# A change to a kernel

A Trainium2 kernel in Tile for eight cores. Each change is traced through the code before it is run; then its result is given, and at the end why.

## The inputs

From the reference program:

~~~python
D_MODEL = 1024
BATCH = 1
SEQ = 1024
DEPTH = 1
DEC_BATCH = 1
DEC_SEQ = 512
PAST_LEN = 128
D_S5 = D_MODEL // 2
S5_GROUP = 16
S5_GROUPS = D_S5 // S5_GROUP
S5_STATE = 64
N_DIR = 2
D_CONV = D_MODEL // 2
CONV_WIDTH = 3
N_MEM = 256
XATTN_HEADS = 4
XATTN_HEAD_DIM = D_MODEL // XATTN_HEADS
D_FF = -(-8 * D_MODEL // (3 * 256)) * 256
N_GATES = 2
D_IN = D_S5 + 3 * D_CONV + N_GATES * D_MODEL
EPS = 1e-6
DT_MIN = 1e-3
DT_MAX = 1e-1
kernel_name = "hybrid_s5_shortconv_memxattn_encoder"
~~~

The reference program's inputs, by name, type and shape, before any split over the cores:

~~~text
x_prompt: bfloat16 [1, 1024, 1024]
x_sample: bfloat16 [1, 512, 1024]
mem_prompt: bfloat16 [1, 256, 1024]
mem_sample: bfloat16 [1, 256, 1024]
norm_mix_g: bfloat16 [1, 1024]
w_in: bfloat16 [1, 1024, 4096]
b_gate: bfloat16 [1, 2048]
s5_a_re: bfloat16 [1, 2, 32, 64]
s5_a_im: bfloat16 [1, 2, 32, 64]
s5_log_dt: bfloat16 [1, 2, 32]
s5_b_re: bfloat16 [1, 2, 32, 64, 16]
s5_b_im: bfloat16 [1, 2, 32, 64, 16]
s5_c_re: bfloat16 [1, 2, 32, 16, 64]
s5_c_im: bfloat16 [1, 2, 32, 16, 64]
s5_d: bfloat16 [1, 512]
w_glu_a: bfloat16 [1, 512, 1024]
w_glu_b: bfloat16 [1, 512, 1024]
conv_w: bfloat16 [1, 3, 512]
w_conv_out: bfloat16 [1, 512, 1024]
w_o: bfloat16 [1, 1024, 1024]
norm_xattn_g: bfloat16 [1, 1024]
norm_mem_g: bfloat16 [1, 1024]
w_q: bfloat16 [1, 1024, 1024]
w_kv: bfloat16 [1, 1024, 2048]
w_xo: bfloat16 [1, 1024, 1024]
norm_ffn_g: bfloat16 [1, 1024]
w_gate_up: bfloat16 [1, 1024, 5632]
w_down: bfloat16 [1, 2816, 1024]
norm_final_g: bfloat16 [1024]
~~~

## The kernel

This version passes the check below.

~~~python
import math
import ml_dtypes
import numpy as np
import concourse.bass as bass
from concourse import mybir
ALL = ("core_a", "core_b", "hbm")
F32 = mybir.dt.float32
BF16 = mybir.dt.bfloat16
FP16 = mybir.dt.float16
AF = mybir.ActivationFunctionType
ALU = mybir.AluOpType
EPS = 1e-6
GROUPS = [list(range(8))]
MAGIC = 12582912.0
TWO_PI = 6.283185
def input_shard_spec():
    return {
        "s5_a_re": (None, None, ALL, None),
        "s5_a_im": (None, None, ALL, None),
        "s5_log_dt": (None, None, ALL),
        "s5_b_re": (None, None, ALL, None, None),
        "s5_b_im": (None, None, ALL, None, None),
        "s5_c_re": (None, None, ALL, None, None),
        "s5_c_im": (None, None, ALL, None, None),
        "s5_d": (None, ALL),
    }
def _consts():
    ident = np.eye(128, dtype=np.float32)
    eg = np.zeros((128, 4, 240), np.float32)
    for g in range(4):
        for p in range(16):
            f = g * 16 + p
            eg[(f % 4) * 16 + f // 4, g, 112 + p] = 1.0
    sel = np.zeros((128, 24), np.float32)
    for j in range(16):
        sel[j, j] = 1.0
    for j in range(8):
        sel[32 + j, 16 + j] = 1.0
    ones = np.ones((128, 128), np.float32)
    cb = np.concatenate([4.0 * ident, eg.reshape(128, -1), sel, ones], axis=1)
    kk = np.zeros((8, 18), np.float32)
    for dg in range(8):
        for j in range(9):
            kk[dg, j] = j if dg < 4 else 8 - j
        for s in range(8):
            kk[dg, 9 + s] = 7 - s if dg < 4 else s
        kk[dg, 17] = 1
    kph = np.concatenate([np.arange(128), np.arange(64), np.arange(64), np.arange(128)]).astype(np.float32)
    m0 = (np.arange(128) < 64).astype(np.float32)
    cols = np.stack([m0, 1 - m0, -m0, m0 - 1, TWO_PI * (2 * m0 - 1), np.full(128, EPS)], 1)
    cf = np.concatenate([np.tile(kk.reshape(1, -1), (128, 1)), np.tile(kph[None], (128, 1)), cols], axis=1)
    hm = np.ones((8, 4), np.float32)
    hm[0, 0] = hm[0, 2] = 0
    hm[7, 1] = hm[7, 3] = 0
    return ident.astype(ml_dtypes.bfloat16), cb.astype(ml_dtypes.bfloat16), cf.astype(np.float32), hm
def kernel(tc, ins, outs):
    nc = tc.nc
    from contextlib import ExitStack
    with ExitStack() as st:
        st.enter_context(nc.allow_non_contiguous_dma(reason="small parameter loads"))
        st.enter_context(nc.allow_low_precision(reason="bf16 activations"))
        cst = st.enter_context(tc.tile_pool(name="cst", bufs=1))
        act = st.enter_context(tc.tile_pool(name="act", bufs=1))
        tmp = st.enter_context(tc.tile_pool(name="tmp", bufs=2))
        wring = st.enter_context(tc.tile_pool(name="wring", bufs=7))
        psp = st.enter_context(tc.tile_pool(name="psp", bufs=8, space=bass.MemoryType.PSUM))
        def psum(dt=F32):
            return psp.tile([128, 512] if dt == F32 else [128, 1024], dt, tag="ps", name="ps")
        rot = st.enter_context(tc.tile_pool(name="rot", bufs=5))
        class View:
            def __init__(self, ap):
                self.ap = ap
            def __getitem__(self, key):
                return self.ap[key]
        def shared(tag, shape, dt, cap):
            t = act.tile([128, cap], dt, tag=tag, name=tag)
            names = "abc"[: len(shape)]
            n = int(np.prod(shape))
            pat = f"p ({' '.join(names)}) -> p {' '.join(names)}"
            return View(t[:, 0:n].rearrange(pat, **dict(zip(names, shape))))
        def ring3(dt=BF16):
            t = rot.tile([128, 8, 192], BF16, tag="r3", name="r3")
            return t if dt == BF16 else View(t[:].bitcast(dt))
        V, S, G, P = nc.vector, nc.scalar, nc.gpsimd, nc.tensor
        pid = nc.sync.partition_id()
        idd = nc.inline_tensor(_consts()[0], name="id_const")
        cb_np, cf_np, hm_np = _consts()[1:]
        cbd = nc.inline_tensor(cb_np, name="cb_const")
        cfd = nc.inline_tensor(cf_np, name="cf_const")
        hmd = nc.inline_tensor(hm_np, name="hm_const")
        identt = cst.tile([128, 128], BF16, name="identt")
        cb = cst.tile([128, cb_np.shape[1]], BF16, name="cb")
        cf = cst.tile([128, cf_np.shape[1]], F32, name="cf")
        hm = cst.tile([4, 1], F32, name="hm")
        xt1 = act.tile([128, 1024], BF16, name="xt1")
        xt2 = act.tile([64, 1024], BF16, name="xt2")
        xt3 = act.tile([128, 1024], BF16, tag="xf0", name="xf0")
        prg = cst.tile([128, 128], BF16, name="prg")
        prm = cst.tile([128, 128], BF16, name="prm")
        ldc = cst.tile([128, 1], BF16, name="ldc")
        V.memset(prg[:], 0.0)
        V.memset(prm[:], 0.0)
        V.memset(xt3[:], 0.0)
        warm = cst.tile([128, 512], BF16, name="warm")
        V.memset(warm[:], 0.0)
        nhalf = cst.tile([128, 4], F32, name="nhalf")
        V.memset(nhalf[:], -0.5)
        ur = act.tile([128, 8, 192], BF16, name="ur")
        V.memset(ur[64:128].bitcast(F32), 0.0)
        ycr = act.tile([128, 8, 512], BF16, name="ycr")
        V.memset(ycr[:].bitcast(F32), 0.0)
        U = act.tile([128, 4, 256], BF16, name="U")
        V.memset(U[:, :, 192:256], 0.0)
        GCS = shared("gh", [8, 2, 256], BF16, 4224)
        V.memset(GCS[:, :, :, 192:256], 0.0)
        V.memset(GCS[:, 0:4, :, 0:1], 0.0)
        V.memset(GCS[:, 4:8, :, 191:192], 0.0)
        bblk = act.tile([128, 8, 240], BF16, name="bblk")
        V.memset(bblk[:].bitcast(F32), 0.0)
        qT = act.tile([128, 8, 192], BF16, name="qT")
        w_in = ins["w_in"][0].rearrange("(k p) m -> p k m", p=128)
        def wblock(src_ap, shape, after=None):
            n = int(np.prod(shape))
            assert n <= 4096
            t = wring.tile([128, 4096], BF16, tag="w", name="w")
            if after is not None:
                V.tensor_copy(t[0:1, 0:1], after)
            v = t[:, 0:n]
            v = v.rearrange("p (a b) -> p a b", a=shape[0])
            nc.sync.dma_start(out=v, in_=src_ap)
            return v
        brw = cst.tile([128, 2, 8, 16], BF16, name="brw")
        crw = cst.tile([128, 2, 2, 64], BF16, name="crw")
        for i, nm in enumerate(["s5_a_re", "s5_a_im"]):
            nc.scalar.dma_start(
                out=prm[i * 8 : i * 8 + 8, :].rearrange("r (h n) -> r h n", h=2),
                in_=ins[nm][0].rearrange("d g n -> (d g) n").unsqueeze(1).to_broadcast([8, 2, 64]),
            )
        G.dma_start(out=ldc[32:40, :], in_=ins["s5_log_dt"][0].rearrange("d (g o) -> (d g) o", o=1))
        G.dma_start(out=prm[40:56, :], in_=ins["b_gate"][0].rearrange("(k p) -> k p", p=128))
        G.dma_start(out=prm[56:68, :], in_=ins["conv_w"][0].rearrange("i (k p) -> (i k) p", p=128))
        G.dma_start(
            out=prm[68:72, :].rearrange("g (s p) -> g s p", s=8),
            in_=ins["s5_d"][0].rearrange("(g p) -> g p", p=16).unsqueeze(1).to_broadcast([4, 8, 16]),
        )
        for i, nm in enumerate(["s5_c_re", "s5_c_im"]):
            G.dma_start(
                out=crw[:, i],
                in_=ins[nm][0].rearrange("d g p n -> (d g p) n").unsqueeze(1).to_broadcast([128, 2, 64]),
            )
        for i, nm in enumerate(["s5_b_re", "s5_b_im"]):
            for h in range(2):
                G.dma_start(out=brw[h * 64 : h * 64 + 64, i], in_=ins[nm][0].rearrange("d g n p -> n (d g) p"))
        for i, nm in enumerate(["norm_xattn_g", "norm_mem_g", "norm_ffn_g", "norm_final_g"]):
            src = ins[nm] if nm == "norm_final_g" else ins[nm][0]
            G.dma_start(out=prg[8 + i * 8 : 16 + i * 8, :], in_=src.rearrange("(k p) -> k p", p=128))
        xp, xs = ins["x_prompt"][0], ins["x_sample"][0]
        nc.sync.dma_start(out=xt1[:], in_=xp[bass.ds(pid * 128, 128), :])
        nc.sync.dma_start(out=xt2[:], in_=xs[bass.ds(pid * 64, 64), :])
        nc.scalar.dma_start(out=identt[:], in_=idd[:, :])
        nc.scalar.dma_start(out=prg[0:8, :], in_=ins["norm_mix_g"][0].rearrange("(k p) -> k p", p=128))
        w_u = wblock(w_in[:, :, 0:512], (8, 512))
        nc.scalar.dma_start(out=cf[:], in_=cfd[:, :])
        nc.sync.dma_start(out=xt3[0:1, :], in_=xp[bass.ds((pid * 128 + 1023) % 1024, 1), :])
        nc.sync.dma_start(out=xt3[1:2, :], in_=xp[bass.ds((pid * 128 + 128) % 1024, 1), :])
        nc.sync.dma_start(out=xt3[2:3, :], in_=xs[bass.ds((pid * 64 + 511) % 512, 1), :])
        nc.sync.dma_start(out=xt3[3:4, :], in_=xs[bass.ds((pid * 64 + 64) % 512, 1), :])
        nc.sync.dma_start(out=hm[:], in_=hmd[bass.ds(pid, 1), :].rearrange("a p -> p a"))
        w_g2 = [wblock(w_in[:, :, 3072:3584], (8, 512))]
        w_g2.append(wblock(w_in[:, :, 3584:4096], (8, 512)))
        ident, ident4 = identt[:], cb[:, 0:128]
        eg = cb[:, 128:1088].rearrange("q (g c) -> q g c", g=4)
        sel24, ones = cb[:, 1088:1112], cb[:, 1112:1240]
        kk = cf[:, 0:144].rearrange("q (d k) -> q d k", d=8)
        kph = cf[:, 144:528].rearrange("q (d c) -> q d c", d=2)
        M0, M1, NM0, NM1, SG2PI, EPSC = (cf[:, 528 + i : 529 + i] for i in range(6))
        with tc.manual_schedule(engines={mybir.EngineType.PE}):
            pw_ = psum()
            for i in range(12):
                P.matmul(pw_[:], lhsT=warm[:, 0:128], rhs=warm[:], start=True, stop=True)
            I32 = mybir.dt.int32
            def rsq_dve(out, ss, w=1, n=1024):
                m = tmp.tile([128, 4], F32, tag="nm_", name="nm_")
                t = tmp.tile([128, 4], F32, tag="nt_", name="nt_")
                np_ = out.shape[0]
                mv, tv = m[0:np_, 0:w], t[0:np_, 0:w]
                V.tensor_scalar(mv, ss, 1.0 / n, EPS, ALU.mult, ALU.add)
                V.tensor_scalar(tv.bitcast(I32), mv.bitcast(I32), 1, None, ALU.arith_shift_right)
                V.tensor_scalar(out.bitcast(I32), tv.bitcast(I32), -1.0, float(0x5F3759DF), ALU.mult, ALU.add)
                for _ in range(3):
                    if w == 1:
                        V.scalar_tensor_tensor(tv, out, mv, out, ALU.mult, ALU.mult)
                    else:
                        V.tensor_tensor(tv, out, out, ALU.mult)
                        V.tensor_tensor(tv, tv, mv, ALU.mult)
                    V.tensor_scalar(tv, tv, -0.5, 1.5, ALU.mult, ALU.add)
                    V.tensor_tensor(out, out, tv, ALU.mult)
            def rsq(out, ss, n=1024):
                V.tensor_scalar(out, ss, 1.0 / n, EPS, ALU.mult, ALU.add)
                G.tensor_tensor(out, out, nhalf[0 : out.shape[0], 0 : out.shape[1]], ALU.pow)
            def square_sum(xt, rows, ss):
                sqj = tmp.tile([128, 1024], BF16, tag="sqj", name="sqj", bufs=1)
                S.activation(sqj[0:rows], xt, AF.Square, accum_out=ss)
            def norm_T(xt, rows, dst, g, rr=None, mask=None, act_half=False, on_act=False):
                if rr is None:
                    ss = tmp.tile([128, 1], F32, tag="ss", name="ss")
                    square_sum(xt, rows, ss[0:rows])
                    rt = tmp.tile([128, 1], F32, tag="rr", name="rr")
                    rr = rt[0:rows, 0:1]
                    rsq_dve(rr, ss[0:rows])
                if mask is not None:
                    V.tensor_tensor(rr[0:4], rr[0:4], mask, ALU.mult)
                dg_ = tmp.tile([128, 128], FP16, tag="dg_", name="dg_")
                if on_act:
                    S.mul(dg_[0:rows], ident[0:rows], rr)
                else:
                    V.tensor_scalar(dg_[0:rows], ident[0:rows], rr, None, ALU.mult)
                n = dst.shape[2]
                for q in range(2):
                    pt = psum()
                    for k in range(4):
                        P.matmul(pt[:, k * 128 : k * 128 + n], lhsT=xt[:, (q * 4 + k) * 128 : (q * 4 + k) * 128 + 128], rhs=dg_[0:rows, 0:n], start=True, stop=True)
                    pv = pt[:].rearrange("p (k t) -> p k t", k=4)[:, :, 0:n]
                    gs = g[:, q * 4 : q * 4 + 4]
                    if on_act or (act_half and q == 1):
                        for k in range(4):
                            S.activation(dst[:, q * 4 + k], pv[:, k], AF.Copy, scale=gs[:, k : k + 1])
                    else:
                        V.tensor_tensor(dst[:, q * 4 : q * 4 + 4], pv, gs.unsqueeze(2).to_broadcast([128, 4, n]), ALU.mult)
            gcol = cst.tile([128, 5, 8], F32, name="gcol")
            pc = psum(BF16)
            P.transpose(pc[:, 0:8], prg[0:8, :], ident[0:8, 0:8])
            pw_ = psum()
            for i in range(7):
                P.matmul(pw_[:], lhsT=warm[:, 0:128], rhs=warm[:], start=True, stop=True)
            V.tensor_copy(gcol[:, 0, :], pc[:, 0:8])
            xT = act.tile([128, 8, 196], FP16, name="xT")
            norm_T(xt1[:], 128, xT[:, :, 0:128], gcol[:, 0, :], act_half=True)
            norm_T(xt2[:], 64, xT[:, :, 128:192], gcol[:, 0, :])
            def mm(ps_ap, blk, m, rhs, kts=8):
                for k in range(kts):
                    P.matmul(ps_ap, lhsT=blk[:, k, m * 128 : m * 128 + 128], rhs=rhs[:, k, :], start=(k == 0), stop=(k == kts - 1))
            usb = act.tile([128, 4, 192], BF16, name="usb")
            wu4 = w_u.rearrange("p k (c t) -> p k t c", t=4)
            for tp in range(2):
                ps = psum()
                for i in range(2):
                    t = tp * 2 + i
                    for k in range(8):
                        P.matmul(ps[:, i * 192 : i * 192 + 192], lhsT=wu4[:, k, t], rhs=xT[:, k, 0:192], start=(k == 0), stop=(k == 7))
                v = ps[:, 0:384].rearrange("p (t c) -> p t c", t=2)
                for i in range(2):
                    o = usb[:, tp * 2 + i].rearrange("p (s c) -> p c s", s=8)
                    V.tensor_copy(o[:, 0:16, :], v[:, i, 0:128].rearrange("p (c s) -> p c s", s=8))
                    V.tensor_copy(o[:, 16:24, :], v[:, i, 128:192].rearrange("p (c s) -> p c s", s=8))
            with tc.collective(replica_groups=GROUPS, shared_outs=[ur[0:64]], sems=1, stream="s5") as cc:
                inc = cc.remote_dma_broadcast_einops(
                    ur[0:64], usb[:], remote_sem=cc.sems[0], rearrange="R (S p) t c -> S (t p) R c"
                )
                cc.wait_inc(cc.sems[0], inc, acquire=[ur[0:64]])
            norm_T(xt3[:], 128, xT[:, :, 192:196], gcol[:, 0, :], mask=hm[:])
            V.tensor_copy(prm[32:40, :], ldc[32:40, 0:1].to_broadcast([8, 128]))
            s5c = cst.tile([128, 40], F32, name="s5c")
            pc = psum(BF16)
            P.transpose(pc[:, 0:64], prm[0:64, :], ident[0:64, 0:64])
            V.tensor_copy(s5c[:], pc[:, 0:40])
            pcol = cst.tile([128, 32], F32, name="pcol")
            pc = psum(BF16)
            P.transpose(pc[:, 0:128], prm[:], ident)
            V.tensor_copy(pcol[:], pc[:, 40:72])
            pc = psum(BF16)
            for i in range(2):
                P.transpose(pc[:, i * 128 : i * 128 + 128], crw[:, i].rearrange("p a n -> p (a n)"), ident)
            cT = act.tile([128, 2, 8, 16], F32, name="cT")
            V.tensor_copy(cT[:], pc[:, 0:256].rearrange("p (i d c) -> p i d c", i=2, d=8))
            bg, cw, dcol = pcol[:, 0:16], pcol[:, 16:28].rearrange("p (i k) -> p k i", i=3), pcol[:, 28:32]
            def small(name, n=8, dt=F32):
                return act.tile([128, n], dt, name=name)
            are, aim, ldt = s5c[:, 0:8], s5c[:, 8:16], s5c[:, 32:40]
            dt_, rho, tau, tr = small("dt_"), small("rho"), small("tau"), small("tr")
            S.activation(dt_[:], ldt, AF.Exp)
            V.tensor_tensor(rho[:], are, dt_[:], ALU.mult)
            V.tensor_tensor(tau[:], aim, dt_[:], ALU.mult)
            V.tensor_scalar(tau[:], tau[:], 1.0 / (2 * math.pi), None, ALU.mult)
            def frac(x, scratch):
                V.tensor_scalar(scratch, x, MAGIC, -MAGIC, ALU.add, ALU.add)
                V.tensor_tensor(x, x, scratch, ALU.subtract)
            frac(tau[:], tr[:])
            tabs = act.tile([128, 4, 8, 18], F32, name="tabs")
            EX, AN, SN, CS = (tabs[:, i] for i in range(4))
            tsc = act.tile([128, 8, 18], F32, name="tsc")
            V.tensor_tensor(EX, kk, rho[:].unsqueeze(2).to_broadcast([128, 8, 18]), ALU.mult)
            S.activation(EX, EX, AF.Exp)
            r8 = small("r8")
            S.activation(r8[:], rho[:], AF.Exp, scale=8.0)
            V.tensor_tensor(AN, kk, tau[:].unsqueeze(2).to_broadcast([128, 8, 18]), ALU.mult)
            frac(AN, tsc[:])
            tau8 = small("tau8")
            V.tensor_scalar(tau8[:], tau[:], 8.0, None, ALU.mult)
            frac(tau8[:], tr[:])
            PA = shared("sc1", [8, 192], F32, 1536)
            PB = shared("sc0", [8, 192], F32, 1536)
            for d in range(2):
                V.tensor_tensor(
                    PA[:, d * 4 : d * 4 + 4], kph[:, d].unsqueeze(1).to_broadcast([128, 4, 192]),
                    tau8[:, d * 4 : d * 4 + 4].unsqueeze(2).to_broadcast([128, 4, 192]), ALU.mult,
                )
            frac(PA[:], PB[:])
            S.activation(SN, AN, AF.Sin, scale=TWO_PI)
            S.activation(CS, AN, AF.Sin, scale=TWO_PI / 2)
            CSI = act.tile([128, 8, 2, 192], BF16, name="CSI")
            S.activation(PB[:], PA[:], AF.Sin, scale=TWO_PI / 2)
            S.activation(CSI[:, :, 1, :], PA[:], AF.Sin, scale=SG2PI)
            S.activation(PB[:], PB[:], AF.Square)
            S.activation(CS, CS, AF.Square)
            V.tensor_scalar(CS, CS, -2.0, 1.0, ALU.mult, ALU.add)
            V.tensor_scalar(CSI[:, :, 0, :], PB[:], -2.0, 1.0, ALU.mult, ALU.add)
            V.memset(CSI[:, 0:4, :, 127:128], 0.0)
            V.memset(CSI[:, 4:8, :, 63:64], 0.0)
            V.tensor_tensor(CS, CS, EX, ALU.mult)
            V.tensor_tensor(SN, SN, EX, ALU.mult)
            D0 = act.tile([128, 8, 192], F32, name="D0")
            G.tensor_copy(D0[:], r8[:].unsqueeze(2).to_broadcast([128, 8, 192]))
            G.memset(D0[:, :, 0:1], 0.0)
            G.memset(D0[:, 0:4, 128:129], 0.0)
            G.memset(D0[:, 4:8, 64:65], 0.0)
            nr, den, fr, fi, q1, al, be, nal = (small(f"s_{i}") for i in range(8))
            c17, s17 = CS[:, :, 17], SN[:, :, 17]
            V.tensor_scalar(nr[:], c17, -1.0, None, ALU.add)
            V.tensor_tensor(den[:], are, are, ALU.mult)
            V.tensor_tensor(q1[:], aim, aim, ALU.mult)
            V.tensor_tensor(den[:], den[:], q1[:], ALU.add)
            V.reciprocal(den[:], den[:])
            V.tensor_tensor(fr[:], nr[:], are, ALU.mult)
            V.tensor_tensor(q1[:], s17, aim, ALU.mult)
            V.tensor_tensor(fr[:], fr[:], q1[:], ALU.add)
            V.tensor_tensor(fr[:], fr[:], den[:], ALU.mult)
            V.tensor_tensor(fi[:], s17, are, ALU.mult)
            V.tensor_tensor(q1[:], nr[:], aim, ALU.mult)
            V.tensor_tensor(fi[:], fi[:], q1[:], ALU.subtract)
            V.tensor_tensor(fi[:], fi[:], den[:], ALU.mult)
            V.tensor_scalar(q1[:], fi[:], M1, None, ALU.mult)
            V.scalar_tensor_tensor(al[:], fr[:], M0, q1[:], ALU.mult, ALU.add)
            V.tensor_scalar(q1[:], fi[:], NM0, None, ALU.mult)
            V.scalar_tensor_tensor(be[:], fr[:], M1, q1[:], ALU.mult, ALU.add)
            def bc8(x):
                return x.unsqueeze(2).to_broadcast([128, 8, 8])
            XY = act.tile([128, 3, 8, 8], F32, name="XY")
            X, Y, Q = XY[:, 0], XY[:, 1], XY[:, 2]
            C9, S9 = CS[:, :, 9:17], SN[:, :, 9:17]
            V.tensor_tensor(X, C9, bc8(al[:]), ALU.mult)
            V.tensor_tensor(Q, S9, bc8(be[:]), ALU.mult)
            V.tensor_tensor(X, X, Q, ALU.add)
            V.tensor_tensor(Y, C9, bc8(be[:]), ALU.mult)
            V.tensor_tensor(Q, S9, bc8(al[:]), ALU.mult)
            V.tensor_tensor(Y, Y, Q, ALU.subtract)
            WST = act.tile([128, 8, 8, 16], BF16, name="WST")
            scb = act.tile([128, 8192], FP16, tag="kva", name="kva")
            scf = scb[:].bitcast(F32)
            w4a, w4b = (scf[:, i * 1152 : i * 1152 + 1024].rearrange("p (a b c) -> p a b c", a=8, b=8) for i in range(2))
            def bc_k(x, n):
                return x.unsqueeze(3).to_broadcast([128, 8, n, 16])
            def bc_p(x, n):
                return x.unsqueeze(2).to_broadcast([128, 8, n, 16])
            V.tensor_tensor(w4a[:], bc_k(X, 8), bc_p(brw[:, 0], 8), ALU.mult)
            V.tensor_tensor(w4b[:], bc_k(Y, 8), bc_p(brw[:, 1], 8), ALU.mult)
            V.tensor_tensor(WST[:], w4a[:], w4b[:], ALU.add)
            G.tensor_copy(bblk[:, 0:4, 112:128], WST[:, 0:4, 7, :])
            G.tensor_copy(bblk[:, 4:8, 112:128], WST[:, 4:8, 0, :])
            hbg = act.tile([128, 16], F32, name="hbg")
            V.tensor_scalar(hbg[:], bg, 0.5, None, ALU.mult)
            tg = act.tile([128, 16, 192], FP16, name="tg")
            def gates(blk, m0):
                for tp in range(2):
                    ps = psum()
                    for i in range(2):
                        mm(ps[:, i * 192 : i * 192 + 192], blk, tp * 2 + i, xT[:, :, 0:192])
                    for i in range(2):
                        m = m0 + tp * 2 + i
                        S.activation(tg[:, m], ps[:, i * 192 : i * 192 + 192], AF.Tanh, bias=hbg[:, m : m + 1], scale=0.5)
            gates(w_g2[0], 8)
            gates(w_g2[1], 12)
            w_gc = wblock(w_in[:, :, 1536:2048], (8, 512))
            w_xc = wblock(w_in[:, :, 512:1024], (8, 512), after=usb[0:1, 3, 191:192])
            nc.sync.dma_start(out=cb[:], in_=cbd[:, :])
            w_gb = wblock(w_in[:, :, 1024:1536], (8, 512))
            pgs = [psum(), psum()]
            for tp in range(2):
                pg = pgs[tp]
                for i in range(2):
                    mm(pg[:, i * 196 : i * 196 + 196], w_gc, tp * 2 + i, xT)
            z = act.tile([128, 4, 196], FP16, name="z")
            for tp in range(2):
                px, pg = psum(), pgs[tp]
                for i in range(2):
                    mm(px[:, i * 196 : i * 196 + 196], w_xc, tp * 2 + i, xT)
                xc = tmp.tile([128, 2, 196], FP16, tag="xc", name="xc")
                S.copy(xc[:], px[:, 0:392].rearrange("p (t c) -> p t c", t=2))
                pgv = pg[:, 0:392].rearrange("p (t c) -> p t c", t=2)
                zz = z[:, tp * 2 : tp * 2 + 2]
                for o, i0, n in ((1, 0, 128), (131, 128, 64)):
                    V.tensor_tensor(zz[:, :, o : o + n], xc[:, :, i0 : i0 + n], pgv[:, :, i0 : i0 + n], ALU.mult)
                zh = zz[:, :, 0:1]
                for j, o in enumerate((0, 129, 130, 195)):
                    V.tensor_tensor(zz[:, :, o : o + 1], xc[:, :, 192 + j : 193 + j], pgv[:, :, 192 + j : 193 + j], ALU.mult)
            cw2 = act.tile([128, 4, 3], F32, name="cw2")
            V.tensor_scalar(cw2[:], cw, 2.0, None, ALU.mult)
            cvin = act.tile([128, 4, 192], FP16, name="cvin")
            for tp in range(2):
                pb = psum()
                for i in range(2):
                    mm(pb[:, i * 192 : i * 192 + 192], w_gb, tp * 2 + i, xT[:, :, 0:192])
                gbs = View(tmp.tile([128, 2, 192], BF16, tag="ab", name="ab")[:].bitcast(FP16))
                S.copy(gbs[:], pb[:, 0:384].rearrange("p (t c) -> p t c", t=2))
                zc = tmp.tile([128, 2, 194], FP16, tag="zc", name="zc")
                zt = tmp.tile([128, 2, 194], FP16, tag="zt", name="zt", bufs=1)
                for i in range(3):
                    o = zc if i == 0 else zt
                    c = cw2[:, tp * 2 : tp * 2 + 2, i : i + 1].to_broadcast([128, 2, 194])
                    G.tensor_tensor(o[:], z[:, tp * 2 : tp * 2 + 2, i : i + 194], c, ALU.mult)
                    if i:
                        G.tensor_tensor(zc[:], zc[:], zt[:], ALU.add)
                cv = cvin[:, tp * 2 : tp * 2 + 2]
                G.tensor_tensor(cv[:, :, 0:128], zc[:, :, 0:128], gbs[:, :, 0:128], ALU.mult)
                G.tensor_tensor(cv[:, :, 128:192], zc[:, :, 130:194], gbs[:, :, 128:192], ALU.mult)
            pc = psum(BF16)
            P.transpose(pc[:, 0:128], prg[:], ident)
            V.tensor_copy(gcol[:, 1:5, :], pc[:, 8:40].rearrange("p (i k) -> p i k", i=4))
            gq = act.tile([128, 8], F32, name="gq")
            V.tensor_scalar(gq[:], gcol[:, 1, :], 0.25, None, ALU.mult)
            w_g0a = wblock(w_in[:, :, 2048:2560], (8, 512))
            mtb = wring.tile([128, 4096], BF16, tag="w", name="w")
            mtv = mtb[:].rearrange("p (i f) -> p i f", i=4)
            for i in range(2):
                nc.sync.dma_start(
                    out=mtv[:, i * 2 : i * 2 + 2, :], in_=ins["mem_prompt" if i == 0 else "mem_sample"][0].rearrange("(i p) f -> p i f", p=128)
                )
            mt = [mtv[:, i] for i in range(4)]
            wkvb = wring.tile([128, 4096], BF16, tag="w", name="w")
            wkv = wkvb[:, 0:2048].rearrange("p (k two m) -> p k two m", k=8, two=2)
            w_kv = ins["w_kv"][0].rearrange("(k p) m -> p k m", p=128)
            nc.sync.dma_start(out=wkv[:, :, 0, :], in_=w_kv[:, :, bass.ds(pid * 128, 128)])
            nc.sync.dma_start(out=wkv[:, :, 1, :], in_=w_kv[:, :, bass.ds(pid * 128 + 1024, 128)])
            mss = cst.tile([128, 4], F32, name="mss")
            mrr = cst.tile([128, 4], F32, name="mrr")
            for i in range(4):
                square_sum(mt[i], 128, mss[:, i : i + 1])
            rsq(mrr[:], mss[:])
            gates(w_g0a, 0)
            for g in range(4):
                ps = psum()
                for s in range(8):
                    P.matmul(
                        ps[:, 0:192].rearrange("p (r c) -> p r c", r=8), lhsT=eg[:, g, (7 - s) * 16 : (7 - s) * 16 + 128],
                        rhs=ur[:, :, s * 24 : s * 24 + 24], start=(s == 0), stop=(s == 7),
                    )
                v = ps[:, 0:192].rearrange("p (r c) -> p r c", r=8)
                S.copy(U[:, g, 0:128].rearrange("p (r c) -> p r c", r=8), v[:, :, 0:16])
                S.copy(U[:, g, 128:192].rearrange("p (r c) -> p r c", r=8), v[:, :, 16:24])
            WS = act.tile([128, 8, 192], BF16, name="WS")
            pw = psum(BF16)
            for dg in range(8):
                P.transpose(pw[:, dg * 128 : dg * 128 + 128], WST[:, dg].rearrange("p s c -> p (s c)"), ident)
            pwv = pw[:].rearrange("p (d c) -> p d c", d=8)
            S.copy(WS[:, :, 0:128], pwv)
            V.tensor_copy(WS[:, :, 128:192], pwv[:, :, 0:64])
            srot = ring3()
            gst = ring3()
            for d in range(2):
                for g in range(4):
                    dg = d * 4 + g
                    ps = psum()
                    for i in range(2):
                        lh = WS[:, dg, i * 64 : i * 64 + 128]
                        rhs = U[:, g, 0:192] if d == 0 else U[:, g, 191::-1]
                        P.matmul(ps[:, i * 192 : i * 192 + 192], lhsT=lh, rhs=rhs, start=True, stop=True)
                    ab = tmp.tile([128, 2, 192], BF16, tag="ab", name="ab")
                    V.tensor_tensor(ab[:], ps[:, 0:384].rearrange("p (i c) -> p i c", i=2), CSI[:, dg], ALU.mult)
                    G.tensor_tensor(srot[:, dg], ab[:, 0], ab[:, 1], ALU.add)
                V.tensor_tensor_scan(
                    gst[:, d * 4 : d * 4 + 4].rearrange("p g c -> p (g c)"),
                    D0[:, d * 4 : d * 4 + 4].rearrange("p g c -> p (g c)"),
                    srot[:, d * 4 : d * 4 + 4].rearrange("p g c -> p (g c)"),
                    0.0, ALU.mult, ALU.add,
                )
                for g in range(4):
                    dg = d * 4 + g
                    o = GCS[:, dg, :, 1:192] if d == 0 else GCS[:, dg, :, 190::-1]
                    (G if dg in (2, 3, 6, 7) else V).tensor_tensor(o, gst[:, dg, 0:191].unsqueeze(1).to_broadcast([128, 2, 191]), CSI[:, dg, :, 0:191], ALU.mult)
            C0, S0 = CS[:, :, 0:9], SN[:, :, 0:9]
            UV = act.tile([128, 5, 8, 9], F32, name="UV")
            V.tensor_scalar(UV[:, 4], S0, NM1, None, ALU.mult)
            V.scalar_tensor_tensor(UV[:, 0], C0, M0, UV[:, 4], ALU.mult, ALU.add)
            V.tensor_scalar(UV[:, 4], C0, NM1, None, ALU.mult)
            V.scalar_tensor_tensor(UV[:, 1], S0, NM0, UV[:, 4], ALU.mult, ALU.add)
            V.tensor_scalar(UV[:, 4], S0, NM0, None, ALU.mult)
            V.scalar_tensor_tensor(UV[:, 2], C0, M1, UV[:, 4], ALU.mult, ALU.add)
            V.tensor_scalar(UV[:, 4], S0, NM1, None, ALU.mult)
            V.scalar_tensor_tensor(UV[:, 3], C0, NM0, UV[:, 4], ALU.mult, ALU.add)
            CA = act.tile([128, 8, 9, 16], BF16, name="CA")
            CB = act.tile([128, 8, 9, 16], BF16, name="CB")
            c4s = [shared(f"sc{i}", [8, 9, 16], F32, 1536) for i in range(2)]
            c4s += [scf[:, i * 1152 : i * 1152 + 1152].rearrange("p (a b c) -> p a b c", a=8, b=9) for i in range(2)]
            for dst, iu, iv, c4a, c4b in ((CA, 0, 1, c4s[0], c4s[2]), (CB, 2, 3, c4s[1], c4s[3])):
                V.tensor_tensor(c4a[:], bc_k(UV[:, iu], 9), bc_p(cT[:, 0], 9), ALU.mult)
                G.tensor_tensor(c4b[:], bc_k(UV[:, iv], 9), bc_p(cT[:, 1], 9), ALU.mult)
                V.tensor_tensor(dst[:], c4a[:], c4b[:], ALU.add)
            mTb = wring.tile([128, 4096], BF16, tag="w", name="w")
            mT = mTb[:].bitcast(FP16).rearrange("p (k t) -> p k t", k=8)
            for i in range(4):
                norm_T(mt[i], 128, mT[:, :, i * 128 : i * 128 + 128], gcol[:, 2, :], rr=mrr[:, i : i + 1], on_act=True)
            Mi = act.tile([128, 4, 128], BF16, name="Mi")
            pm = psum()
            for g in range(4):
                n = 0
                for s in range(8):
                    cf_ = CA[:, g].rearrange("p k c -> p (k c)")
                    P.matmul(
                        pm[:, g * 128 + s * 16 : g * 128 + 128], lhsT=bblk[:, g, (7 - s) * 16 : (7 - s) * 16 + 128], rhs=cf_[:, 0 : (8 - s) * 16],
                        start=(n == 0), stop=False, skip_group_check=True,
                    )
                    n += 1
                for s in range(8):
                    cb_ = CA[:, 4 + g].rearrange("p k c -> p (k c)")
                    P.matmul(
                        pm[:, g * 128 : g * 128 + (s + 1) * 16], lhsT=bblk[:, 4 + g, (7 - s) * 16 : (7 - s) * 16 + 128], rhs=cb_[:, (8 - s) * 16 : 144],
                        start=False, stop=(s == 7), skip_group_check=True,
                    )
            for g in range(4):
                V.scalar_tensor_tensor(Mi[:, g], ident, dcol[:, g : g + 1], pm[:, g * 128 : g * 128 + 128], ALU.mult, ALU.add)
            gates(wblock(w_in[:, :, 2560:3072], (8, 512)), 4)
            yout = []
            for b, nm in ((0, "yp"), (1, "ys")):
                ps = psum()
                for g in range(4):
                    o = ps[:, g * 128 : g * 128 + 128]
                    P.matmul(o, lhsT=U[:, g, b * 128 : b * 128 + 128], rhs=Mi[:, g], start=True, stop=False)
                    for i, tab in ((0, CA), (1, CB)):
                        P.matmul(o, lhsT=GCS[:, g, i, b * 128 : b * 128 + 128], rhs=tab[:, g, 1:9].rearrange("p k c -> p (k c)"), start=False, stop=False)
                    for i, tab in ((0, CA), (1, CB)):
                        lh = GCS[:, 4 + g, i, b * 128 : b * 128 + 128]
                        P.matmul(o, lhsT=lh, rhs=tab[:, 4 + g, 0:8].rearrange("p k c -> p (k c)"), start=False, stop=(i == 1))
                y = act.tile([128, 512], BF16, name=nm)
                n = 128 if b == 0 else 64
                S.activation(
                    y[0:n].rearrange("q (g p s) -> q g s p", s=8, g=4),
                    ps[0:n].rearrange("q (g s p) -> q g s p", g=4, s=8),
                    AF.Gelu_apprx_tanh,
                )
                yout.append(y)
            with tc.collective(replica_groups=GROUPS, shared_outs=[ycr[:]], sems=1, stream="s5") as cc:
                i1 = cc.remote_dma_broadcast_einops(ycr[0:16], yout[0][:], remote_sem=cc.sems[0], rearrange="R (S c) e -> S c R e")
                i2 = cc.remote_dma_broadcast_einops(ycr[32:40], yout[1][0:64], remote_sem=cc.sems[0], rearrange="R (S c) e -> S c R e")
                cc.wait_inc(cc.sems[0], i1 + i2, acquire=[ycr[:]])
            kvlb = act.tile([128, 1024], BF16, tag="xf1", name="xf1")
            kvl = View(kvlb[:].bitcast(FP16))
            ps = psum()
            for k in range(8):
                P.matmul(ps[:], lhsT=wkv[:, k, 0, :], rhs=mT[:, k, :], start=(k == 0), stop=(k == 7))
            S.copy(kvl[:, 0:512], ps[:])
            ps = psum()
            for i in range(4):
                for k in range(8):
                    P.matmul(ps[:, i * 128 : i * 128 + 128], lhsT=mT[:, k, i * 128 : i * 128 + 128], rhs=wkv[:, k, 1, :], start=(k == 0), stop=(k == 7))
            S.copy(kvl[:, 512:1024], ps[:])
            kva = shared("kva", [8, 1024], FP16, 8192)
            with tc.collective(replica_groups=GROUPS, shared_outs=[kva[:]], sems=1, stream="kv") as cc:
                inc = cc.remote_dma_broadcast_einops(kva[:], kvl[:], remote_sem=cc.sems[0], repeat="R p c -> S p R c")
                cc.wait_inc(cc.sems[0], inc, acquire=[kva[:]])
            w_cv = wblock(ins["w_conv_out"][0].rearrange("(k p) m -> p k m", p=128), (4, 1024))
            cg = ring3(FP16)
            for tp in range(4):
                ps = psum()
                for i in range(2):
                    mm(ps[:, i * 192 : i * 192 + 192], w_cv, tp * 2 + i, cvin, kts=4)
                V.scalar_tensor_tensor(
                    cg[:, tp * 2 : tp * 2 + 2], tg[:, 8 + tp * 2 : 10 + tp * 2], 1.0,
                    ps[:, 0:384].rearrange("p (t c) -> p t c", t=2), ALU.add, ALU.mult,
                )
            yT = act.tile([128, 4, 192], BF16, name="yT")
            ycv = ycr[:].rearrange("q R (e s) -> q (R e) s", s=8)
            for fp in range(2):
                ps = psum()
                for fi_ in range(2):
                    ft = fp * 2 + fi_
                    for s in range(8):
                        P.matmul(
                            ps[:, fi_ * 192 + s * 24 : fi_ * 192 + s * 24 + 24],
                            lhsT=ycv[:, ft * 128 : ft * 128 + 128, s], rhs=sel24, start=True, stop=True,
                        )
                v = ps[:, 0:384].rearrange("p (f s c) -> p f c s", f=2, s=8)
                for o, c0, c1 in ((0, 0, 16), (128, 16, 24)):
                    n = (c1 - c0) * 8
                    V.tensor_copy(
                        yT[:, fp * 2 : fp * 2 + 2, o : o + n].rearrange("p f (c s) -> p f c s", s=8), v[:, :, c0:c1, :]
                    )
        wga = wblock(ins["w_glu_a"][0].rearrange("(k p) m -> p k m", p=128), (4, 1024))
        wgb = wblock(ins["w_glu_b"][0].rearrange("(k p) m -> p k m", p=128), (4, 1024))
        mg = ring3(FP16)
        for m in range(8):
            ps = psum()
            mm(ps[:, 192:384], wgb, m, yT, kts=4)
            mm(ps[:, 0:192], wga, m, yT, kts=4)
            tb = tmp.tile([128, 192], FP16, tag="tb", name="tb")
            S.activation(tb[:], ps[:, 192:384], AF.Tanh, scale=0.5)
            t1 = tmp.tile([128, 192], FP16, tag="t1", name="t1")
            V.scalar_tensor_tensor(t1[:], tb[:], 1.0, ps[:, 0:192], ALU.add, ALU.mult)
            V.scalar_tensor_tensor(t1[:], tg[:, m], 1.0, t1[:], ALU.add, ALU.mult)
            V.tensor_tensor(mg[:, m], t1[:], cg[:, m], ALU.add)
        def w1024(nm):
            w = ins[nm][0].rearrange("(k p) m -> p k m", p=128)
            return [wblock(w[:, :, i * 512 : i * 512 + 512], (8, 512)) for i in range(2)]
        wo = w1024("w_o")
        h1 = shared("sc0", [8, 192], F32, 1536)
        hg = ring3()
        sq = ring3()
        for tp in range(4):
            ps = psum()
            for i in range(2):
                m = tp * 2 + i
                o = ps[:, i * 192 : i * 192 + 192]
                blk, mm_ = wo[m // 4], m % 4
                for k in range(8):
                    P.matmul(o, lhsT=blk[:, k, mm_ * 128 : mm_ * 128 + 128], rhs=mg[:, k], start=(k == 0), stop=False, skip_group_check=True)
                P.matmul(o[:, 0:128], lhsT=xt1[:, m * 128 : m * 128 + 128], rhs=ident4, start=False, stop=False, skip_group_check=True)
                P.matmul(o[:, 128:192], lhsT=xt2[:, m * 128 : m * 128 + 128], rhs=ident4[0:64, 0:64], start=False, stop=True, skip_group_check=True)
            v = ps[:, 0:384].rearrange("p (t c) -> p t c", t=2)
            sl = slice(tp * 2, tp * 2 + 2)
            V.tensor_tensor(hg[:, sl], v, gq[:, sl].unsqueeze(2).to_broadcast([128, 2, 192]), ALU.mult)
            S.activation(sq[:, sl], v, AF.Square, scale=0.25)
            S.mul(h1[:, sl], v, 0.25)
        def token_stats(sq_, dst):
            pr = psum()
            for b in range(2):
                for k in range(8):
                    P.matmul(pr[:, b : b + 1], lhsT=sq_[:, k, b * 64 : b * 64 + 128], rhs=ones[:, 0:1], start=(k == 0), stop=(k == 7), skip_group_check=True)
            rsq(dst, pr[:, 0:2])
        ra = act.tile([128, 2], F32, name="ra")
        nra = act.tile([128, 2], F32, name="nra")
        wq = w1024("w_q")
        PT = ring3()
        oT = ring3()
        token_stats(sq, ra[:])
        V.tensor_scalar(nra[:], ra[:], -1.0 / 16, None, ALU.mult)
        V.tensor_scalar(ra[:], ra[:], 1.0 / 16, None, ALU.mult)
        for h in range(4):
            ps = psum()
            for i in range(2):
                m = h * 2 + i
                mm(ps[:, i * 192 : i * 192 + 192], wq[m // 4], m % 4, hg)
            S.copy(qT[:, h * 2 : h * 2 + 2, :], ps[:, 0:384].rearrange("p (t c) -> p t c", t=2))
        for h in range(4):
            sc = psum()
            for b in range(2):
                for k in range(2):
                    P.matmul(
                        sc[:, b * 256 : b * 256 + 256], lhsT=qT[:, h * 2 + k, b * 64 : b * 64 + 128],
                        rhs=kva[:, h * 2 + k, b * 256 : b * 256 + 256], start=(k == 0), stop=(k == 1),
                    )
            mx = tmp.tile([128, 2], F32, tag="mx", name="mx")
            sm = tmp.tile([128, 2], F32, tag="sm", name="sm")
            pb_ = tmp.tile([128, 2, 256], BF16, tag="pb_", name="pb_")
            V.reduce_max(mx[:], sc[:].rearrange("p (b m) -> p b m", b=2), axis=mybir.AxisListType.X)
            V.tensor_tensor(mx[:], mx[:], nra[:], ALU.mult)
            for b in range(2):
                S.activation(
                    pb_[:, b], sc[:, b * 256 : b * 256 + 256], AF.Exp,
                    bias=mx[:, b : b + 1], scale=ra[:, b : b + 1], accum_out=sm[:, b : b + 1],
                )
            V.reciprocal(sm[:], sm[:])
            for b in range(2):
                V.tensor_scalar(pb_[:, b], pb_[:, b], sm[:, b : b + 1], None, ALU.mult)
            pt = psum(BF16)
            for b in range(2):
                for j in range(2):
                    e = j * 2 + b
                    P.transpose(pt[:, e * 128 : e * 128 + 128], pb_[:, b, j * 128 : j * 128 + 128], ident)
            ptv = pt[:, 0:512].rearrange("p (j c) -> p j c", j=2)
            V.tensor_copy(PT[:, h * 2 : h * 2 + 2, 0:128], ptv[:, :, 0:128])
            V.tensor_copy(PT[:, h * 2 : h * 2 + 2, 128:192], ptv[:, :, 192:256])
            ps = psum()
            for dh in range(2):
                for b in range(2):
                    n = 128 if b == 0 else 64
                    for j in range(2):
                        vcol = 512 + (b * 2 + j) * 128
                        P.matmul(
                            ps[:, dh * 192 + b * 128 : dh * 192 + b * 128 + n], lhsT=kva[:, h * 2 + dh, vcol : vcol + 128],
                            rhs=PT[:, h * 2 + j, b * 128 : b * 128 + n], start=(j == 0), stop=(j == 1),
                        )
            S.copy(oT[:, h * 2 : h * 2 + 2], ps[:, 0:384].rearrange("p (t c) -> p t c", t=2))
        wx = w1024("w_xo")
        h2 = shared("sc1", [8, 192], F32, 1536)
        hg2 = ring3()
        sq2 = ring3()
        for tp in range(4):
            ps = psum()
            for i in range(2):
                m = tp * 2 + i
                mm(ps[:, i * 192 : i * 192 + 192], wx[m // 4], m % 4, oT)
            sl = slice(tp * 2, tp * 2 + 2)
            V.tensor_tensor(h2[:, sl], ps[:, 0:384].rearrange("p (t c) -> p t c", t=2), h1[:, sl], ALU.add)
            V.tensor_tensor(hg2[:, sl], h2[:, sl], gcol[:, 3, sl].unsqueeze(2).to_broadcast([128, 2, 192]), ALU.mult)
            S.activation(sq2[:, sl], h2[:, sl], AF.Square)
        rbc = act.tile([128, 2], F32, name="rbc")
        token_stats(sq2, rbc[:])
        rdg = act.tile([128, 192], FP16, name="rdg")
        V.tensor_scalar(rdg[:, 0:128], ident, rbc[:, 0:1], None, ALU.mult)
        V.tensor_scalar(rdg[:, 128:192], ident[:, 64:128], rbc[:, 1:2], None, ALU.mult)
        pr = psum()
        P.matmul(pr[:, 0:192], lhsT=ones, rhs=rdg[:], start=True, stop=True)
        rb = act.tile([128, 192], F32, name="rb")
        V.tensor_copy(rb[:], pr[:, 0:192])
        wgu = ins["w_gate_up"][0].rearrange("(k p) (two m) -> p k two m", p=128, two=2)
        hf = shared("gh", [22, 192], BF16, 4224)
        for q in range(11):
            t = wring.tile([128, 4096], BF16, tag="w", name="w")
            blk = t[:].rearrange("p (k two m) -> p k two m", k=8, two=2)
            for two in range(2):
                nc.sync.dma_start(out=blk[:, :, two, :], in_=wgu[:, :, two, q * 256 : q * 256 + 256])
            for i in range(2):
                ps = psum()
                for two in range(2):
                    for k in range(8):
                        P.matmul(ps[:, two * 192 : two * 192 + 192], lhsT=blk[:, k, two, i * 128 : i * 128 + 128], rhs=hg2[:, k], start=(k == 0), stop=(k == 7))
                gu = tmp.tile([128, 2, 192], BF16, tag="ab", name="ab")
                V.tensor_tensor(gu[:], ps[:, 0:384].rearrange("p (t c) -> p t c", t=2), rb[:].unsqueeze(1).to_broadcast([128, 2, 192]), ALU.mult)
                sl_ = tmp.tile([128, 192], BF16, tag="sl_", name="sl_")
                S.activation(sl_[:], gu[:, 0], AF.Silu)
                V.tensor_tensor(hf[:, q * 2 + i], sl_[:], gu[:, 1], ALU.mult)
        wdn = ins["w_down"][0].rearrange("(k p) m -> p k m", p=128)
        wd = []
        for q in range(6):
            nk = 4 if q < 5 else 2
            wd.append(wblock(wdn[:, q * 4 : q * 4 + nk, :], (nk, 1024)))
        gath = []
        for b in range(2):
            n = 128 if b == 0 else 64
            c0 = b * 128
            sq3 = ring3()
            h3 = ring3()
            for tp in range(4):
                ps = psum()
                for i in range(2):
                    m = tp * 2 + i
                    for k in range(22):
                        P.matmul(ps[:, i * n : i * n + n], lhsT=wd[k // 4][:, k % 4, m * 128 : m * 128 + 128], rhs=hf[:, k, c0 : c0 + n], start=(k == 0), stop=(k == 21))
                sl = slice(tp * 2, tp * 2 + 2)
                hs = tmp.tile([128, 2, 128], F32, tag="hs", name="hs")
                V.tensor_tensor(hs[:, :, 0:n], ps[:, 0 : 2 * n].rearrange("p (t c) -> p t c", t=2), h2[:, sl, c0 : c0 + n], ALU.add)
                S.activation(sq3[:, sl, 0:n], hs[:, :, 0:n], AF.Square)
                V.tensor_tensor(h3[:, sl, 0:n], hs[:, :, 0:n], gcol[:, 4, sl].unsqueeze(2).to_broadcast([128, 2, n]), ALU.mult)
            pr = psum()
            for k in range(8):
                P.matmul(pr[0:n, 0:1], lhsT=sq3[:, k, 0:n], rhs=ones[:, 0:1], start=(k == 0), stop=(k == 7))
            rf = tmp.tile([128, 1], F32, tag="rf", name="rf")
            rsq(rf[0:n], pr[0:n, 0:1])
            pt = psum(BF16)
            for k in range(8):
                P.transpose(pt[0:n, k * 128 : k * 128 + 128], h3[:, k, 0:n], ident)
            fo = act.tile([128, 1024], BF16, tag=f"xf{b}", name=f"xf{b}")
            V.tensor_scalar(fo[0:n, 0:512], pt[0:n, 0:512], rf[0:n, 0:1], None, ALU.mult)
            S.mul(fo[0:n, 512:1024], pt[0:n, 512:1024], rf[0:n, 0:1])
            if b == 0:
                gas = []
                for q in range(2):
                    gb = wring.tile([128, 4096], BF16, tag="w", name="w")
                    gas.append((gb[:].rearrange("p (r f) -> p r f", r=8), slice(q * 512, q * 512 + 512)))
            else:
                gb = act.tile([128, 8192], FP16, tag="kva", name="kva")
                gas = [(gb[0:n].bitcast(BF16).rearrange("p (r f) -> p r f", r=8), slice(0, 1024))]
            gath.append((b, n, fo, gas))
            with tc.collective(replica_groups=GROUPS, shared_outs=[g_ for g_, _ in gas], sems=1, stream=f"out{b}") as cc:
                inc = 0
                for g_, sl in gas:
                    inc += cc.remote_dma_broadcast_einops(g_, fo[0:n, sl], remote_sem=cc.sems[0], repeat="R p c -> S p R c")
                cc.wait_inc(cc.sems[0], inc, acquire=[g_ for g_, _ in gas])
            for g_, sl in gas:
                nc.sync.dma_start(out=outs[b][0].rearrange("(r t) f -> t r f", t=n)[:, :, sl], in_=g_)
~~~

## The check

Each version is built for the chip and then run in the instruction-level simulator with its race detector on. The run must end, and the outputs must be finite and agree with the reference within bounds. A version can fail by a data race, a semaphore race, a deadlock, NaN or inf, wrong values, a read of memory that it has not written, or a refusal by the build. The simulator fills memory that was never written with NaN and refuses most reads of bytes that still belong to an earlier tile. Tile gives a tile its slot at its first write; tiles of one tag take their slots in the order in which the code first writes them, while other ready work may be reordered; a deadlock over slots is found when the kernel is built.

## Change 1, to the kernel above

~~~diff
--- before.py
+++ after.py
@@ -3,6 +3,7 @@
 import numpy as np
 import concourse.bass as bass
 from concourse import mybir
+from concourse.libnrt import PhysicalAddress, get_dma_mask_from_physical, logical_to_physical_core_id
 ALL = ("core_a", "core_b", "hbm")
 F32 = mybir.dt.float32
 BF16 = mybir.dt.bfloat16
@@ -107,7 +108,7 @@
         V.memset(nhalf[:], -0.5)
         ur = act.tile([128, 8, 192], BF16, name="ur")
         V.memset(ur[64:128].bitcast(F32), 0.0)
-        ycr = act.tile([128, 8, 512], BF16, name="ycr")
+        ycr = act.tile([128, 8, 512], BF16, tag="ycr", name="ycr")
         V.memset(ycr[:].bitcast(F32), 0.0)
         U = act.tile([128, 4, 256], BF16, name="U")
         V.memset(U[:, :, 192:256], 0.0)
@@ -733,7 +734,34 @@
         for q in range(6):
             nk = 4 if q < 5 else 2
             wd.append(wblock(wdn[:, q * 4 : q * 4 + nk, :], (nk, 1024)))
-        gath = []
+        def to_rank0(fo, n, gas, stream):
+            bufs = [g_ for g_, _ in gas]
+            with tc.collective(replica_groups=GROUPS, shared_outs=bufs, sems=1, stream=stream) as cc:
+                for arm in tc.SwitchCoreId([mybir.EngineType.Pool], n=256):
+                    rank = arm.logical % 8
+                    def core(k):
+                        return logical_to_physical_core_id(arm.logical - rank + k, arm.node_id_4, trn_type="TRN2")
+                    if rank == 0:
+                        cc.wait_entry_barrier(synchronizes=bufs)
+                        inc = sum(bin(get_dma_mask_from_physical(core(k), core(0))).count("1") for k in range(1, 8))
+                        cc.wait_inc(cc.sems[0], inc * len(gas), acquire=bufs)
+                    else:
+                        to = PhysicalAddress.from_phys(core(0), node_id=arm.node_id_4)
+                        for g_, sl in gas:
+                            cc.remote_dma(
+                                g_[:, rank, :], fo[0:n, sl], remote_sem=cc.sems[0], pid=to.pnc, routing_id=to.rid,
+                                dma_engine_mask=get_dma_mask_from_physical(core(rank), core(0)),
+                            )
+        gb0 = act.tile([128, 8192], FP16, tag="kva", name="kva")
+        gb1 = act.tile([128, 8, 512], BF16, tag="ycr", name="ycr")
+        gb2 = wring.tile([128, 4096], BF16, tag="w", name="w")
+        gath = [
+            [(gb0[:].bitcast(BF16).rearrange("p (r f) -> p r f", r=8), slice(0, 1024))],
+            [(gb1[0:64], slice(0, 512)), (gb2[0:64].rearrange("p (r f) -> p r f", r=8), slice(512, 1024))],
+        ]
+        G.memset(gb0[:].bitcast(F32), 0.0)
+        G.memset(gb1[0:64].bitcast(F32), 0.0)
+        G.memset(gb2[0:64].bitcast(F32), 0.0)
         for b in range(2):
             n = 128 if b == 0 else 64
             c0 = b * 128
@@ -761,19 +789,9 @@
             fo = act.tile([128, 1024], BF16, tag=f"xf{b}", name=f"xf{b}")
             V.tensor_scalar(fo[0:n, 0:512], pt[0:n, 0:512], rf[0:n, 0:1], None, ALU.mult)
             S.mul(fo[0:n, 512:1024], pt[0:n, 512:1024], rf[0:n, 0:1])
-            if b == 0:
-                gas = []
-                for q in range(2):
-                    gb = wring.tile([128, 4096], BF16, tag="w", name="w")
-                    gas.append((gb[:].rearrange("p (r f) -> p r f", r=8), slice(q * 512, q * 512 + 512)))
-            else:
-                gb = act.tile([128, 8192], FP16, tag="kva", name="kva")
-                gas = [(gb[0:n].bitcast(BF16).rearrange("p (r f) -> p r f", r=8), slice(0, 1024))]
-            gath.append((b, n, fo, gas))
-            with tc.collective(replica_groups=GROUPS, shared_outs=[g_ for g_, _ in gas], sems=1, stream=f"out{b}") as cc:
-                inc = 0
-                for g_, sl in gas:
-                    inc += cc.remote_dma_broadcast_einops(g_, fo[0:n, sl], remote_sem=cc.sems[0], repeat="R p c -> S p R c")
-                cc.wait_inc(cc.sems[0], inc, acquire=[g_ for g_, _ in gas])
+            orow = outs[b][0].rearrange("(r t) f -> t r f", t=n)
+            nc.sync.dma_start(out=orow[:, 0, :], in_=fo[0:n])
+            gas = gath[b]
+            to_rank0(fo, n, gas, f"out{b}")
             for g_, sl in gas:
-                nc.sync.dma_start(out=outs[b][0].rearrange("(r t) f -> t r f", t=n)[:, :, sl], in_=g_)
+                nc.sync.dma_start(out=orow[:, 1:8, sl], in_=g_[:, 1:8, :])
~~~

### Trace

1. Hunks in order.
- Import: `PhysicalAddress`, `get_dma_mask_from_physical`, `logical_to_physical_core_id`.
- `ycr`: gains an explicit `tag="ycr"`.
- New `to_rank0`: a collective with one semaphore, a Pool-only switch over core ids, an arm for rank 0 that waits and an arm for ranks 1 to 7 that sends.
- New tiles before the last loop: `gb0` (tag `kva`), `gb1` (tag `ycr`), `gb2` (tag `w`), each cleared by a `G.memset`.
- Loop tail: the broadcast gather goes away. Row block 0 of each output comes from local `fo`, blocks 1 to 7 from the gather buffer.

2. Shapes. `gb0` is [128, 8192] FP16, viewed as BF16 [128, 8, 1024]; its F32 view is [128, 4096]. `gb1[0:64]` is [64, 8, 512]. `gb2[0:64]` is [64, 4096], viewed as [64, 8, 512]. For b=0, `g_[:, rank, :]` is [128, 1024] against `fo[0:128, 0:1024]`. For b=1 it is [64, 512] twice, against `fo[0:64, 0:512]` and `fo[0:64, 512:1024]`. Stores: `orow[:, 1:8, sl]` is [128, 7, 1024], then [64, 7, 512] twice. All agree. The memsets are on SBUF, which GpSimd may write, and start at partition 0.

3. Does the `kva` slot change hands safely? Tiles of the tag in order are `scb`, the `kva` gather, then `gb0`. The last readers of `kva` are the attention matmuls of h=3, `lhsT=kva[:, h * 2 + dh, vcol : vcol + 128]`. The memset of `gb0` is the first write and waits for their release. Nothing after it reads the old view; `scf` last served the CA/CB tables. Remote writes into the old `kva` were all counted by its `wait_inc`. This closes.

4. Does the `ycr` slot? Its readers are the `yT` matmuls with `lhsT=ycv[...]`. The `ycv` view is not used later. The earlier collective acquired `ycr[:]`, so no peer write is outstanding. Capacity is 8*512 BF16 in both tiles. The memset covers partitions 0 to 63 and the later store reads only those, so `gb1[64:128]` being unwritten is harmless.

5. Does the ring `w` with seven slots jam? Order of first writes: the gate/up tiles q=0..10, `wd` 0..5, then `gb2`. The `wd` tiles follow the slots of q=4..9, and `gb2` takes that of q=10, free after its matmuls. At the last loop the live tiles are 6 + 1 = 7, exactly the ring. No further `wblock` follows. The old code needed an eighth, so pressure falls. Does the Pool memset waiting for q=10 block a Pool instruction that q=10 needs? The Pool work ahead of q=10 is the `pow` in `token_stats(sq2, rbc[:])`, written earlier. In the last loop the `pow` of `rsq(rf...)` comes after q=10 by data anyway. No cycle.

6. Space: three tiles reuse existing tags with no larger shape (`kva` 8192 FP16, `ycr` 8*512 BF16, `w` 4096 BF16), so SBUF does not grow.

7. Can a sender write before rank 0's memset? `shared_outs=bufs` names the buffers, and this core's readiness comes after earlier accesses of them, as it must for `ycr`, which is also memset before its collective. The rank-0 arm calls `cc.wait_entry_barrier(synchronizes=bufs)` because it issues no send. The sending arms call only `cc.remote_dma`. Whether that call holds the send for the barrier is inside the builder and not printed; the earlier broadcasts also carry no explicit barrier call, which is consistent with the send doing it but is not proof.

8. Do the semaphore counts agree? Sender k uses mask `get_dma_mask_from_physical(core(rank), core(0))`. Rank 0 sums the bit count of the same function for k=1..7 and multiplies by `len(gas)`: 1 for b=0, 2 for b=1. Each k is taken once per buffer. With a mask of m bits, b=0 expects the sum of seven m's and b=1 twice that. The Trainium skill's DMA page says each participating engine's last descriptor posts a +1 on the semaphore, which supports counting bits, although what the builder does with the mask is not printed. The total is waited in one go, so no intermediate value is trusted; the page warns that two DMAs in flight sharing a semaphore only spoil a partial wait. The senders do not wait for arrivals, and each collective has its own stream, `out0` or `out1`.

9. Are the core numbers right? `core(k)` uses `arm.logical - rank + k` with `rank = arm.logical % 8`. For logical 0, `core(0)` is logical 0. For logical 5, `core(0)` is 0 and `core(5)` is 5. For logical 13, rank is 5 and `core(0)` is 8. `core` is called at once within its own arm, so the closure over `rank` holds no stale value. The destination is `g_[:, rank, :]`, disjoint over the seven senders.

10. Do the local stores race? `orow[:, 0, :]` reads `fo`, as the remote sends do; reads together are harmless. The `fo` tiles are tagged `xf0` and `xf1`, different for the two trips, with no successor. Output blocks 0 and 1..7 do not overlap. On rank 0 the store of blocks 1..7 reads `g_` after `acquire=bufs` on Pool, which the tile dependencies carry to the SP queue. On other ranks the store reads memset zeros: written bytes, finite.

11. Do wrong values follow? On rank 0, block 0 is its own tokens: `xt1` was loaded from `pid * 128`, and for `pid` 0 that is rows 0..127. Blocks 1..7 are the peers' `fo`, in the order of `pid`. This equals the old gather, provided `pid` is the logical rank. On ranks 1 to 7 block 0 holds the wrong rows and the rest is zero. If the check compares every core's outputs this gives wrong values; if it takes rank 0's, nothing is lost. The printed code has `input_shard_spec` only, and the comparison is not printed. The memsets fit a design in which the other cores need only be finite.

12. Does the arm structure hang? Ranks 1 to 7 do not wait for arrivals, and rank 0 waits for seven senders whose `fo` depends only on local work and on earlier collectives common to all. Rank 0's Pool blocks in `out0` before the b=1 `pow`; the senders do not need rank 0's b=1 result. No cycle appears.

13. Weighing: slots, shapes, counts and row order close. What stays open is whether outputs of cores other than 0 are compared (wrong values) and whether the send holds the barrier itself (a data race). The riskiest new access is the peers' write into `gb0`, covered by `shared_outs=bufs` and by `cc.wait_inc(cc.sems[0], inc * len(gas), acquire=bufs)`. The forecast is a pass, with wrong values as the main alternative.

Verdict before the run: it passes the check (chance of passing: 71 in 100).

### Result

The version passed the check.

## Why change 1 passed

A near version read memory that it had not written, or went out of bounds:

~~~text
concourse.bass_interp.WorkerFailure: Worker process crashed during simulation: 5 (exit code 1)
Worker 5 raised RuntimeError: Attempt to read data for sbuf tensor kva_2583 (id: 251) accessed memory that's potentially conflicting with
- kva_1170 (line 77, id: 127)
~~~

From that version to this one:

~~~diff
--- before.py
+++ after.py
@@ -109,5 +109,5 @@
         ur = act.tile([128, 8, 192], BF16, name="ur")
         V.memset(ur[64:128].bitcast(F32), 0.0)
-        ycr = act.tile([128, 8, 512], BF16, name="ycr")
+        ycr = act.tile([128, 8, 512], BF16, tag="ycr", name="ycr")
         V.memset(ycr[:].bitcast(F32), 0.0)
         U = act.tile([128, 4, 256], BF16, name="U")
@@ -753,4 +753,14 @@
                                 dma_engine_mask=get_dma_mask_from_physical(core(rank), core(0)),
                             )
+        gb0 = act.tile([128, 8192], FP16, tag="kva", name="kva")
+        gb1 = act.tile([128, 8, 512], BF16, tag="ycr", name="ycr")
+        gb2 = wring.tile([128, 4096], BF16, tag="w", name="w")
+        gath = [
+            [(gb0[:].bitcast(BF16).rearrange("p (r f) -> p r f", r=8), slice(0, 1024))],
+            [(gb1[0:64], slice(0, 512)), (gb2[0:64].rearrange("p (r f) -> p r f", r=8), slice(512, 1024))],
+        ]
+        G.memset(gb0[:].bitcast(F32), 0.0)
+        G.memset(gb1[0:64].bitcast(F32), 0.0)
+        G.memset(gb2[0:64].bitcast(F32), 0.0)
         for b in range(2):
             n = 128 if b == 0 else 64
@@ -782,12 +792,5 @@
             orow = outs[b][0].rearrange("(r t) f -> t r f", t=n)
             nc.sync.dma_start(out=orow[:, 0, :], in_=fo[0:n])
-            if b == 0:
-                gb = act.tile([128, 8192], FP16, tag="kva", name="kva")
-                gas = [(gb[:].bitcast(BF16).rearrange("p (r f) -> p r f", r=8), slice(0, 1024))]
-            else:
-                gas = []
-                for q in range(2):
-                    gb = wring.tile([128, 4096], BF16, tag="w", name="w")
-                    gas.append((gb[0:64].rearrange("p (r f) -> p r f", r=8), slice(q * 512, q * 512 + 512)))
+            gas = gath[b]
             to_rank0(fo, n, gas, f"out{b}")
             for g_, sl in gas:
~~~

The easiest place to break was the gather buffer on ranks 1 to 7. Only rank 0 receives, yet every core runs `nc.sync.dma_start(out=orow[:, 1:8, sl], in_=g_[:, 1:8, :])`. The rule, from the check's own text, is that most reads of bytes still belonging to an earlier tile are refused.

`G.memset(gb0[:].bitcast(F32), 0.0)` and its two siblings keep this right. Each core itself writes the new tile, so the bytes belong to it and are defined on cores that receive nothing.

The near version has no such memsets and takes `gb` under tag `kva` inside the b == 0 branch. Its message comes from worker 5, a core that only sends: the read of `kva_2583` met bytes conflicting with `kva_1170`. The message names both tiles; the reader is the output store, since the code has no other read of that buffer.

On rank 0 the peers' writes are covered by `cc.wait_inc(cc.sems[0], inc * len(gas), acquire=bufs)`: the call holds no engine, but the later store from those buffers waits for the count. Row block 0 of the gather is never read; block 0 of the output comes from `fo`.

On a chip. No chip run of this version is shown, and a pass in the simulator leaves that open.

The trace in hindsight. Step 10 decided it: the other ranks' stores read "memset zeros: written bytes, finite".

Step 12 is false in "Rank 0's Pool blocks in `out0`" if that means for the arrivals: without `block_collective=True` the `wait_inc` executes nothing and holds no engine; the later store waits. Its conclusion of no cycle stands. Step 10's "reads `g_` after `acquire=bufs` on Pool" has the same fault: no Pool wait is carried to the SP queue, and the store itself waits for the count.

Step 7 left open whether the send holds the barrier, and step 11 whether cores other than 0 are compared. The pass shows that neither fails this check; it does not show the mechanism of either. Step 8 rested on the mask's unseen handling; its factors, 1 buffer then 2, recount correctly, and the simulator accepted the totals.

To carry over. When a gather to all cores becomes a send to one, check every core that still reads the receive buffer: a core that receives nothing needs its own write of those bytes before the read.
